# A change to a kernel

A Trainium2 kernel in raw Bass. Each change is traced through the code before it is run; then its result is given, and at the end why.

## The inputs

From the reference program:

~~~python
D_MODEL = 2048
BATCH = 1
SEQ = 256
DEPTH = 1
DEC_BATCH = 8
DEC_SEQ = 8
PAST_LEN = 2048
PAGE_SIZE = 128
E_A = D_MODEL // 2
HA = 4
DA = E_A // HA
CHUNK = 128
HB = 4
E_B = D_MODEL // 2
DV = E_B // HB
DK = DV // 2
K_B = HB * DK
GATE_RANK = 16
GATE_TAU = 16.0
GLA_CHUNK = 16
PLE_DIM = 256
EPS = 1e-6
SPLIT_SIZES = (E_A, E_A, E_A, K_B, K_B, E_B, E_B, GATE_RANK, D_MODEL, D_MODEL)
N_IN = sum(SPLIT_SIZES)
kernel_name = "hybrid_gmlp_gla_gated_merge_step"
_drawn_inputs = setup_inputs
def setup_inputs(seed: int = 0) -> dict:
    key = jax.random.key(seed)
    ks = jax.random.split(key, 20)
    f32 = jnp.float32
    nrm = lambda k, shape, scale: jax.random.normal(k, shape, f32) * scale
    return {
        "x_prompt": nrm(ks[0], (BATCH, SEQ, D_MODEL), 1.0),
        "x_sample": nrm(ks[1], (DEC_BATCH, DEC_SEQ, D_MODEL), 1.0),
        "p_prompt": nrm(ks[2], (DEPTH, BATCH, SEQ, PLE_DIM), 1.0),
        "p_sample": nrm(ks[3], (DEPTH, DEC_BATCH, DEC_SEQ, PLE_DIM), 1.0),
        "state_gla": nrm(ks[4], (DEPTH, DEC_BATCH, HB, DK, DV), 0.5),
        "g_pre": 1.0 + nrm(ks[5], (DEPTH, D_MODEL), 0.05),
        "w_in": nrm(ks[6], (DEPTH, D_MODEL, N_IN), D_MODEL ** -0.5),
        "g_v": 1.0 + nrm(ks[7], (DEPTH, E_A), 0.05),
        "w_s": nrm(ks[8], (DEPTH, HA, CHUNK, CHUNK), CHUNK ** -0.5),
        "b_s": 1.0 + nrm(ks[9], (DEPTH, HA, CHUNK), 0.1),
        "w_a2": nrm(ks[10], (DEPTH, GATE_RANK, K_B), GATE_RANK ** -0.5),
        "b_a": nrm(ks[11], (DEPTH, K_B), 0.1),
        "g_o": 1.0 + nrm(ks[12], (DEPTH, HB, DV), 0.05),
        "w_pa": nrm(ks[13], (DEPTH, E_A, D_MODEL), E_A ** -0.5),
        "w_pb": nrm(ks[14], (DEPTH, E_B, D_MODEL), E_B ** -0.5),
        "w_o": nrm(ks[15], (DEPTH, D_MODEL, D_MODEL), D_MODEL ** -0.5),
        "g_post": 1.0 + nrm(ks[16], (DEPTH, D_MODEL), 0.05),
        "w_pg": nrm(ks[17], (DEPTH, D_MODEL, D_MODEL), D_MODEL ** -0.5),
        "w_pe": nrm(ks[18], (DEPTH, PLE_DIM, D_MODEL), PLE_DIM ** -0.5),
    }
def setup_inputs(seed=0):
    import zlib
    import numpy as np
    out = dict(_drawn_inputs(seed))
    spreads = {}
    factors = {}
    for name, (base, spread) in spreads.items():
        noise = np.random.default_rng([zlib.crc32(name.encode()), seed]).standard_normal(out[name].shape)
        drawn = base * np.exp(spread * noise) if base else spread * noise
        out[name] = __import__('jax').numpy.asarray(drawn.astype(out[name].dtype))
    for name, factor in factors.items():
        out[name] = (out[name] * factor).astype(out[name].dtype)
    return out
~~~

## The kernel

This version passes the check below. Parts that the changes do not touch are left out, as marked.

~~~python
from contextlib import ExitStack, contextmanager
import concourse.bass as bass
import numpy as np
from concourse import mybir
F32, F32R, I32 = mybir.dt.float32, mybir.dt.float32r, mybir.dt.int32
ACT = mybir.ActivationFunctionType
ALU = mybir.AluOpType
P = 128
D = 2048
SEQ, CHUNK = 256, 128
DEC_B, DEC_L = 8, 8
DEC = DEC_B * DEC_L
T = SEQ + DEC
EA = EB = D // 2
HA, HB = 4, 4
WAVE = 4
DV, DK = EB // HB, EB // HB // 2
RANK, TAU, EPS = 16, 16.0, 1e-6
PLE = 256
KX = D // P
KE = EA // P
UK = 8
BLK = 32
NBLK = SEQ // BLK
MID = BLK // 2 - 1
GRP = BLK // DEC_L
S_K = 0
S_Q = S_K + HB
S_V = S_Q + HB
S_ZB = S_V + KE
S_VA = S_ZB + KE
S_ZA = S_VA + KE
S_U = S_ZA + KE
S_GATE = S_U + KE
S_WO = S_GATE + 3 * KX
S_PE = S_WO + KX
S_PG = S_PE + 2
STEPS = S_PG + KX
UNITS = 2 * STEPS
C_GPRE, C_GV, C_GO, C_BA, C_GPOST, C_PARAMS = 0, KX, KX + KE, KX + 2 * KE, KX + 2 * KE + HB, 2 * KX + 2 * KE + HB
C_ID, C_ONE, C_ATT, C_ATS, C_RESET = 0, P, 2 * P, 3 * P, 3 * P + DEC
C_LOWER = C_RESET + T
C_CONSTS = C_LOWER + 1
class Tally:
    def __init__(self, sem, value=0):
        self.sem, self.base, self.k = sem, value, 0
    @property
    def value(self):
        return self.base + self.k
    def up(self, ins):
        ins.then_inc(self.sem, 1)
        self.k += 1
    def next(self, eng, n=1):
        self.k += n
        eng.wait_ge(self.sem, self.value)
@contextmanager
def repeat(eng, n, per):
    starts = {t: t.value for t in per}
    with eng.Fori(0, n) as i:
        for t, by in per.items():
            t.base, t.k = starts[t] + by * i, 0
        yield i
        for t, by in per.items():
            assert t.k == by, (t.sem, t.k, by)
    for t, by in per.items():
        t.base, t.k = starts[t] + by * n, 0
def build(nc, A, O):
    ctx = ExitStack()
    with ctx:
        XC = 8
        XB = KX // XC
        def sem(name):
            return ctx.enter_context(nc.semaphore(name))
        KB = 1024
        start = -(-nc.sbuf_base // 64) * 64
        SMALL = 19 * KB + 256 + 512 + 32
        total = 188 * KB + SMALL
        ctx.enter_context(nc.sbuf_tensor("arena", [P, (total + start - nc.sbuf_base + 3) // 4 + 1], F32))
        def at(name, off, shape, dtype=F32):
            assert off + int(np.prod(shape[1:])) * 4 <= total, name
            return nc.alloc_sbuf_tensor_at(name, shape, dtype, offset=start + off)
        W0, XG0, M0, Y0, X0, C0 = 0, 48 * KB, 88 * KB, 128 * KB, 168 * KB, 188 * KB
        TB = T * 4
# ... lines 84 to 119 left out
        q_x = at("q_among_zeros", M0 + 7 * slot, [P, HB, DEC_B, BLK])
        oq = at("o_old_states", M0 + 5 * slot + 2 * TB, [P, DEC_B // GRP, DV])
        za_gate = at("za_gate", M0, [P, KE, T])
        va_t = at("va_tokens", Y0 + 28 * KB, [P, 2, EA])
# ... lines 124 to 132 left out
        mlo = at("m_lo", M0 + 20 * KB, [P, KX, T], F32R)
        vx_t = at("v_stacked_rows", Y0, [P, DEC_B, DV], F32R)
        kx_t = at("k_stacked_rows", Y0 + 8 * KB, [P, DEC_B, DK], F32R)
        v_ts = at("v_tokens_dec", Y0 + 12 * KB, [DEC, EB])
        att_s = at("att_dec", Y0 + 16 * KB, [DEC, HB, DEC])
# ... lines 138 to 144 left out
        AK_PARTS = ((0, 0, HB, ak_hi_0), (1, 0, HB // 2, ak_hi_1[0]), (1, HB // 2, HB, ak_hi_1[1]))
        ak_lo = at("att_and_kd_lo", Y0 + 28 * KB, [P, 2, HB, SEQ + DK], F32R)
        wr_raw = at("w_alr_raw", Y0 + 23 * KB, [P, KX, BLK])
        wr = at("w_alr_scaled", Y0 + 25 * KB, [P, KX, BLK])
        places = [at(f"state_dec{n}", o, [P, HB, DV]) for n, o in
                  enumerate((M0 + 4 * slot, M0, M0 + 4 * KB, Y0 + 17 * KB, Y0 + 24 * KB, M0 + 6 * slot))]
        s0 = [places[n] for n in (0, 1, 2, 4, 3, 5, 0, 4)]
# ... lines 152 to 175 left out
        def col(c, i):
            return par[:, c + i:c + i + 1]
        def new_tokens(x):
            return x[:, :, SEQ:T].rearrange("p h (b t) -> p b h t", t=DEC_L)
        bank = [ctx.enter_context(nc.psum_tensor(f"bank{b}", [P, 512], F32)) for b in range(8)]
        VT_STEPS = {S_V + 5: (0, 4), S_V + 7: (4, 2), S_ZB: (6, 2), S_ZB + 2: (8, 8), S_ZB + 5: (16, 8), S_ZB + 6: (24, 8)}
        KT_STEPS = {S_ZB + 3: (0, 8), S_ZB + 4: (8, 8)}
        OP_BANKS = (0, 2, 3, 4, 5, 6, 7, 1)
        PE_BANKS = ((4, 5, 6, 7), (0, 1, 2, 3), (4, 5, 6, 7), (0, 1, 2, 3))
        VAT_STEPS = (0, 0, 0, 0, 4, 4, 4, 4, 0, 3, 5, 5, 3)
        O_NORM = S_ZA + 5
        D64, D128, DDEC = NBLK, NBLK + 4, NBLK + 5
        PG_BANKS = (4, 5, 6, 7)
        SP_BANKS = (2, 3, 5, 6, 7, 4, 2, 3)
        Q_BANKS = (6, 7, 0, 1)
        NORM_BANK = 3
# ... lines 192 to 230 left out
        oq_done, oq_copied = sem("o_old_states_done"), sem("o_old_states_copied")
        kv_done, st_ready = sem("kv_done"), sem("st_ready")
        o_done, o_copied = sem("o_done"), sem("o_copied")
        ws_masked = sem("ws_masked")
# ... lines 235 to 254 left out
        r_rows = nc.dram_tensor("r_rows", (HB, T), F32, kind="Internal").ap()
        v_rows = nc.dram_tensor("v_rows", (DEC_B, 2, 2, DEC_L, EB), F32, kind="Internal").ap()
        k_rows = nc.dram_tensor("k_rows", (DEC_B, 2, 2, DEC_L, HB * DK), F32, kind="Internal").ap()
        block = ctx.enter_context(nc.Block())
        @block.sync
        def _(sp):
            def load_x(c):
                sp.dma_start(x_sb[:, XB * c:XB * c + XB, :], A["x_t"][:, XB * c:XB * c + XB, :])\
                  .then_inc(x_loaded[c], 16)
            def load_unit(u):
                sp.dma_start(raw[:, u % 4], A["w_units"][u]).then_inc(raw_loaded[u % 4], 16)
# ... lines 266 to 268 left out
            for k in (2, 3):
                half = slice(WAVE * (k % 2), WAVE * (k % 2) + WAVE)
                sp.dma_start(x_sb[:, k:k + 1, :], A["x_t"][:, k:k + 1, :]).then_inc(x_third if k == 2 else x_loaded[1], 16)
                sp.dma_start(raw[:, 1, half], A["w_units"][1][:, half]).then_inc(w_third if k == 2 else raw_loaded[1], 16)
# ... lines 273 to 284 left out
            def store_part(part, twin):
                sp.dma_start(v_rows[:, twin, part], v_parts[:, part, :].bitcast(F32)).then_inc(rows_stored, 16)
                sp.dma_start(k_rows[:, part, twin], k_parts[:, part, :].bitcast(F32)).then_inc(rows_stored, 16)
            def load_rows(h):
                rows = slice(BLK * h, BLK * h + BLK)
                sp.dma_start(vx_t[rows, :, :].bitcast(F32), v_rows[:, :, :, :, DV * h:DV * h + DV]
                             .rearrange("b m n t v -> (m n t) b v")).then_inc(rows_loaded, 16)
                sp.dma_start(kx_t[rows, :, :].bitcast(F32), k_rows[:, :, :, :, DK * h:DK * h + DK]
                             .rearrange("b m n t v -> (m n t) b v")).then_inc(rows_loaded, 16)
            turn = (S_ZB + 6) // 2
# ... lines 295 to 316 left out
        def _(act):
            sig_t, m_full_t, out_t = Tally(sig_done), Tally(m_full), Tally(out_ready)
            def copy_o_and_state(i):
                act.wait_ge(op_done, i + 1)
                act.activation(o_sb[:, i, 0:SEQ], bank[OP_BANKS[i]][:, 0:SEQ], ACT.Copy).then_inc(op_copied, 1)
                act.activation(st[:, i, :], bank[OP_BANKS[i]][:, SEQ:SEQ + DK], ACT.Copy).then_inc(op_copied, 1)
            def split_hi(s, i=None, halves=(0, 1)):
                for half in halves:
                    q = 2 * (s % 2) + half
                    turn = 16 * ((s + 2) // 2 + 1)
                    used = 2 * (s + 2) + half - 3
                    act.wait_ge(raw_loaded[q], turn if i is None else 16 * i + turn)
                    act.wait_ge(units_used, used if i is None else 4 * i + used)
                    act.activation(whi[:, q], raw[:, q], ACT.Copy).then_inc(hi_ready, 1)
# ... lines 331 to 357 left out
            def root(n, out, x):
                act.wait_ge(var_ready, n)
                act.activation(out, x, ACT.Sqrt).then_inc(r_ready, 1)
# ... lines 361 to 382 left out
            def sigmoid(s):
                act.wait_ge(acc_read, s + 1)
                sig_t.up(act.activation(sig[:, s % 2, :], tmp[:, s % 2, :], ACT.Sigmoid))
            def load_s0(b):
                act.dma_start(s0[b][:], A["s0"][b].rearrange("h d v -> d h v")).then_inc(s0_loaded[b], 16)
            def finish(b):
                act.wait_ge(st_ready, HB * (b + 1))
                act.dma_start(O["st_dec"][b].rearrange("h d v -> d h v"), s0[b][:]).then_inc(s0_stored[b], 16)
            def round_v(n):
                act.wait_ge(vt_ready, 16 * (n + 1))
                act.activation(v_hi[:, 4 * n:4 * n + 4],
                               v_t[:, :, 512 * n:512 * n + 512].rearrange("p c (i f) -> p i c f", f=P), ACT.Copy)\
                   .then_inc(vp_hi, 1)
            def round_att_and_kd(lo, hi):
                for c, h0, h1, x in AK_PARTS:
                    act.activation(x[:, :, max(lo - P * c, 0):hi - P * c], ak[:, c, h0:h1, max(lo, P * c):hi], ACT.Copy)\
                       .then_inc(ak_rounded, 1)
# ... lines 400 to 467 left out
            for b, s in enumerate(range(S_ZA, S_U)):
                if b == 0:
                    act.wait_ge(oq_done, DEC_B)
                    for g in range(2):
                        act.activation(oq[:, g, :], bank[2 + g][:, 0:DV], ACT.Copy).then_inc(oq_copied, 1)
                split_hi(s)
                if b == 0:
# ... lines 475 to 548 left out
            def round_h(k):
                act.wait_ge(h_full, k + 1)
                act.activation(mhi[:, k, :], h_sb[:, k, :], ACT.Copy).then_inc(h_rounded, 1)
# ... lines 552 to 572 left out
            def last_gate(s, b, i=None, used=None, at_=None):
                used = used or 2 * s + 2
                if s >= S_PG + 2:
                    n = S_PE + s - S_PG - 1
                    act.wait_ge(acc_read, n if i is None else 2 * i + n)
                act.wait_ge(units_used, used if i is None else 4 * i + used)
                sig_t.up(act.activation(sig[:, b, :], bank[at_ or b][:, 0:T], ACT.Sigmoid))
            def store(j):
                out_t.next(act)
                act.dma_start(O["y"][:, j, :], pe_out[:, j, :]).then_inc(out_stored, 16)
# ... lines 583 to 600 left out
        def _(dve):
# ... lines 602 to 605 left out
            out_t = Tally(out_ready)
            st_t = Tally(st_ready)
            def then(ins):
                own.up(ins)
                dve.wait_ge(dve_own, own.value)
            def low(q, ready, used):
                dve.wait_ge(hi_ready, ready)
                dve.wait_ge(units_used, used)
                dve.tensor_tensor(wlo[:, q], raw[:, q], whi[:, q].bitcast(F32), ALU.subtract).then_inc(lo_ready, 1)
            def split_lo(s, i=None):
                for half in range(2):
                    u = 2 * (s + 2) + half
                    low(2 * (s % 2) + half, *((u + 1, u - 3) if i is None else (4 * i + (u + 1), 4 * i + (u - 3))))
            def sums(s, i=None, by=4):
                dve.wait_ge(units_used, 2 * s + 2 if i is None else by * i + (2 * s + 2))
            def variance(out, src, n):
                then(dve.tensor_scalar(out, src, 1.0 / n, EPS, ALU.mult, ALU.add))
                dve.reciprocal(out, out).then_inc(var_ready, 1)
            dve.wait_ge(par_loaded, 16)
            def add_squares(c):
                dve.wait_ge(squared, c + 1)
                then(dve.tensor_tensor(squares[:, 0:2, :], squares[:, 0:2, :], squares[:, 2 * c:2 * c + 2, :], ALU.add))
# ... lines 628 to 660 left out
            def add_in_parts(parts, total, x, y):
                own.up(dve.tensor_tensor(parts[:, 0, :], x, y, ALU.add))
                then(dve.tensor_tensor(total, x, y, ALU.add))
                return dve.tensor_tensor(parts[:, 1, :], total, parts[:, 0, :].bitcast(F32), ALU.subtract)
# ... lines 665 to 668 left out
            def spans():
                prompt = [x[:, :, 0:SEQ].rearrange("p h (c t) -> p h c t", t=BLK) for x in (cum, q_mid, k_dec)]
                dec = [x[:, :, SEQ:T].rearrange("p h (c t) -> p h c t", t=DEC_L) for x in (cum, k_dec)]
                mid = prompt[0][:, :, :, MID:MID + 1].to_broadcast([P, HB, NBLK, BLK])
                end = prompt[0][:, :, :, BLK - 1:BLK].to_broadcast([P, HB, NBLK, BLK])
                end_d = dec[0][:, :, :, DEC_L - 1:DEC_L].to_broadcast([P, HB, DEC_B, DEC_L])
                dve.tensor_tensor(prompt[1], prompt[0], mid, ALU.subtract).then_inc(spans_ready, 1)
                dve.tensor_copy(q_mid[:, :, SEQ:T], cum[:, :, SEQ:T]).then_inc(spans_ready, 1)
                dve.tensor_tensor(prompt[2], end, prompt[0], ALU.subtract).then_inc(spans_ready, 1)
                dve.tensor_tensor(dec[1], end_d, dec[0], ALU.subtract).then_inc(spans_ready, 1)
# ... lines 679 to 716 left out
            def keep_decays():
                dve.wait_ge(exps_ready, 1)
                then(dve.tensor_copy(decays[:, :, 0:NBLK], ends))
                then(dve.tensor_tensor(decays[:, :, D64:D64 + 4], decays[:, :, 0:NBLK:2], decays[:, :, 1:NBLK:2], ALU.mult))
                own.up(dve.tensor_tensor(decays[:, :, D128:D128 + 1], decays[:, :, D64 + 2:D64 + 3],
                                         decays[:, :, D64 + 3:D64 + 4], ALU.mult))
                then(dve.tensor_copy(decays[:, :, DDEC:DDEC + DEC_B], ends_d))
            blk_k = k_dec[:, :, 0:SEQ].rearrange("p h (c t) -> p h c t", t=BLK)
            blk_q = q_dec[:, :, 0:SEQ].rearrange("p h (c t) -> p h c t", t=BLK)
            def decayed(out, x, d0, d1=None, step=1, positions=BLK):
                if d0 is None:
                    return dve.tensor_copy(out, x)
                n = 1 if d1 is None else len(range(d0, d1, step))
                by = decays[:, :, d0:(d0 + 1 if d1 is None else d1):step]
                if n == 1:
                    return dve.tensor_tensor(out, x, by.to_broadcast([P, HB, positions]), ALU.mult)
                by = by.rearrange("p h (c o) -> p h c o", o=1).to_broadcast([P, HB, n, positions])
                return dve.tensor_tensor(out, x, by, ALU.mult)
            def gla_inputs(t):
                if t == 1:
                    keep_decays()
                    then(dve.tensor_tensor(q_dec[:], q_dec[:], q_sb[:], ALU.mult))
                elif t == 2:
                    dve.wait_ge(exps_ready, 2)
                    dve.tensor_tensor(k_mid[:], k_mid[:], k_sb[:], ALU.mult).then_inc(gla_in, 1)
                    own.up(decayed(q_64[:, :, :, 0:BLK], blk_q[:, :, 2::4, :], None))
                    then(decayed(q_64[:, :, :, BLK:2 * BLK], blk_q[:, :, 3::4, :], 2, NBLK, 4))
                elif t == 3:
                    dve.wait_ge(exps_ready, 4)
                    dve.tensor_tensor(q_mid[:], q_mid[:], q_sb[:], ALU.mult).then_inc(gla_in, 1)
                    own.up(decayed(q_128[:, :, 0:BLK], blk_q[:, :, 4, :], None))
                    own.up(decayed(q_128[:, :, BLK:2 * BLK], blk_q[:, :, 5, :], 4))
                    then(decayed(q_128[:, :, 2 * BLK:P], q_64[:, :, 1, :], D64 + 2, positions=64))
                elif t == 4:
                    then(dve.tensor_tensor(k_dec[:], k_dec[:], k_sb[:], ALU.mult))
                    own.up(decayed(k_64[:, :, :, 0:BLK], blk_k[:, :, 0::4, :], 1, NBLK, 4))
                    then(decayed(k_64[:, :, :, BLK:2 * BLK], blk_k[:, :, 1::4, :], None))
                elif t == 5:
                    own.up(decayed(k_128[:, :, 0:2 * BLK], k_64[:, :, 0, :], D64 + 1, positions=64))
                    own.up(decayed(k_128[:, :, 2 * BLK:3 * BLK], blk_k[:, :, 2, :], 3))
                    own.up(decayed(k_128[:, :, 3 * BLK:P], blk_k[:, :, 3, :], None))
                    dve.wait_ge(dve_own, own.value)
                    decayed(k_256[:, :, 0:P], k_128[:], D128, positions=P).then_inc(gla_in, 1)
                elif t == 6:
                    decayed(k_256[:, :, P:P + 64], k_64[:, :, 1, :], D64 + 3, positions=64).then_inc(gla_in, 1)
                    decayed(k_256[:, :, P + 64:P + 96], blk_k[:, :, 6, :], 7).then_inc(gla_in, 1)
                    dve.tensor_copy(k_256[:, :, P + 96:SEQ], blk_k[:, :, 7, :]).then_inc(gla_in, 1)
            def k_dec_to_tokens(n):
                ct, pf = n // 4, n % 4
                rows, to = slice(BLK * ct, BLK * ct + BLK), slice(BLK * pf, BLK * pf + BLK)
                dve.transpose(k_ts[rows, :].rearrange("p (h f) -> p h f", f=DK)[:, :, to],
                              k_dec[to, :, SEQ + BLK * ct:SEQ + BLK * ct + BLK]).then_inc(kts_ready, 1)
            def v_dec_to_tokens(n):
                ct, pf = n // 4, n % 4
                rows, to = slice(BLK * ct, BLK * ct + BLK), slice(BLK * pf, BLK * pf + BLK)
                dve.transpose(v_ts[rows, :].rearrange("p (i f) -> p i f", f=P)[:, :, to],
                              v_sb[to, :, SEQ + BLK * ct:SEQ + BLK * ct + BLK]).then_inc(vts_ready, 1)
            def v_to_tokens(n):
                tiles, ct, pf = slice(4 * (n // 16), 4 * (n // 16) + 4), n // 4 % 4, n % 4
                rows, to = slice(BLK * ct, BLK * ct + BLK), slice(BLK * pf, BLK * pf + BLK)
                dve.transpose(v_t[rows, :, :].rearrange("p c (i f) -> p i c f", f=P)[:, tiles, :, to],
                              v_sb[to, tiles, 0:SEQ].rearrange("p i (c q t) -> p i c q t", c=2, t=BLK)[:, :, :, ct, :])\
                   .then_inc(vt_ready, 1)
            def some_v_to_tokens(s):
                if s in VT_STEPS:
                    first, n = VT_STEPS[s]
                    dve.wait_ge(acc_read, S_V + 4 if first + n <= 16 else S_V + KE)
                    for m in range(first, first + n):
                        v_to_tokens(m)
            for t, s in enumerate(range(S_V, S_ZB)):
                split_lo(s)
                sums(s)
                acc_t.up(dve.tensor_tensor(v_sb[:, t, :], bank[s % 2][:, 0:T], r, ALU.mult))
                if t == 0:
                    spans()
                else:
                    gla_inputs(t - 1)
                if t >= 6:
                    dve.wait_ge(dve_own, own.value)
                    for n in range(4 * (t - 6), 4 * (t - 6) + 4):
                        k_dec_to_tokens(n)
                some_v_to_tokens(s)
            def gate_input(s, n):
                sums(s)
                if n >= 2:
                    dve.wait_ge(gate_ready, n - 1)
                acc_t.up(dve.tensor_tensor(tmp[:, s % 2, :], bank[s % 2][:, 0:T], r, ALU.mult))
            def k_to_tokens(n):
                ct, pf = n // 4, n % 4
                rows, to = slice(BLK * ct, BLK * ct + BLK), slice(BLK * pf, BLK * pf + BLK)
                dve.transpose(ak[rows, :, :, SEQ:SEQ + DK].rearrange("p c h f -> p h c f")[:, :, :, to],
                              k_256[to, :, :].rearrange("p h (c q t) -> p h c q t", c=2, t=BLK)[:, :, :, ct, :])\
                   .then_inc(kdt_ready, 1)
            for t, s in enumerate(range(S_ZB, S_VA)):
                split_lo(s)
                gate_input(s, t)
                if t == 0:
                    dve.wait_ge(att_zeroed, 3)
                    dve.wait_ge(att_done, 1)
                    for c in range(2):
                        for g in range(4):
                            b0, b1 = BLK * g, BLK * g + BLK
                            mask = con[b0:b1, C_ATT + b0:C_ATT + b1].bitcast(I32).unsqueeze(1).to_broadcast([BLK, HB, BLK])
                            last = dve.copy_predicated(ak[b0:b1, c, :, P * c + b0:P * c + b1], mask,
                                                       bank[4][b0:b1, P * c:P * c + P]
                                                       .rearrange("p (h t) -> p h t", h=HB))
                        last.then_inc(att_masked, 1)
                    for h in range(HB):
                        r0 = DEC * (h % 2)
                        last = dve.copy_predicated(att_s[:, h, :], con[r0:r0 + DEC, C_ATS:C_ATS + DEC].bitcast(I32),
                                                   bank[3][r0:r0 + DEC, DEC * (h // 2):DEC * (h // 2) + DEC])
                    last.then_inc(att_masked, 1)
                if t == 1:
                    dve.wait_ge(acc_read, S_V + KE)
                    for n in range(2 * (P // BLK)):
                        v_dec_to_tokens(n)
                some_v_to_tokens(s)
                if s in KT_STEPS:
                    first, n = KT_STEPS[s]
                    dve.wait_ge(gla_in, 6)
                    for m in range(first, first + n):
                        k_to_tokens(m)
            def new_state(b):
                dve.wait_ge(kv_done, b + 1)
                dve.wait_ge(oq_done, b + 1)
                for h in range(HB):
                    kv = bank[4 + h][:, DV * (b % 2):DV * (b % 2) + DV]
                    st_t.up(dve.scalar_tensor_tensor(s0[b][:, h, :], s0[b][:, h, :],
                                                     decays[:, h, DDEC + b:DDEC + b + 1], kv, ALU.mult, ALU.add))
            def va_to_tokens(n):
                tiles = slice(4 * (n // 16), 4 * (n // 16) + 4)
                pf, ct = n // 4 % 4, n % 4
                rows, to = slice(BLK * pf, BLK * pf + BLK), slice(BLK * ct, BLK * ct + BLK)
                x = va_sb[rows, tiles, 0:SEQ].rearrange("p i (c t) -> p i c t", t=BLK)[:, :, ct::4, :]
                dst = va_t[to, :, :].rearrange("p c (i f) -> p i c f", f=P)
                dve.transpose(dst[:, tiles, :, rows], x).then_inc(vat_ready, 1)
            def some_to_tokens(step):
                if VAT_STEPS[step]:
                    dve.wait_ge(acc_read, S_VA + (4 if step < KE else KE))
                for n in range(sum(VAT_STEPS[:step]), sum(VAT_STEPS[:step + 1])):
                    va_to_tokens(n)
            for c, s in enumerate(range(S_VA, S_ZA)):
                if c >= 2:
                    new_state(c - 2)
                some_to_tokens(c)
                split_lo(s)
                sums(s)
                acc_t.up(dve.tensor_tensor(va_sb[:, c, :], bank[s % 2][:, 0:T], r, ALU.mult))
            cv_s = cv[:].rearrange("p i (b s) -> p i b s", s=DEC_L)
            sum_s = sp_sb[:, :, SEQ:T].rearrange("p i (b t) -> p i b t", t=DEC_L)
            part_s = sp_part[:].rearrange("p i (b t) -> p i b t", t=DEC_L)
            def spatial_dec(positions):
                for n in positions:
                    x = cv_s[:, :, :, n:n + 1].to_broadcast([P, KE, DEC_B, DEC_L - n])
                    w = wb[:, n, :, n:].unsqueeze(2).to_broadcast([P, KE, DEC_B, DEC_L - n])
                    if n == 0:
                        then(dve.tensor_tensor(sum_s, x, w, ALU.mult))
                    else:
                        then(dve.tensor_tensor(part_s[:, :, :, n:], x, w, ALU.mult))
                        then(dve.tensor_tensor(sum_s[:, :, :, n:], sum_s[:, :, :, n:], part_s[:, :, :, n:], ALU.add))
            for b, s in enumerate(range(S_ZA, S_U)):
                if b < 2:
                    new_state(DEC_B - 2 + b)
                if b < 5:
                    some_to_tokens(KE + b)
                split_lo(s)
                if b == 0:
                    dve.wait_ge(sum_done, 2)
                    variance(tmp[:, 2, 0:DEC + 2], bank[2][:, 0:DEC + 2], EA)
                gate_input(s, KE + b)
                if s == O_NORM:
                    dve.wait_ge(sum_done, 3)
                    variance(r_heads[:, :], bank[4][:, 0:T], DV)
                if b == 1:
                    dve.wait_ge(r_ready, 2)
                    then(dve.tensor_tensor(cv[:], va_sb[:, :, SEQ:T], tmp[:, 2, 0:DEC].unsqueeze(1).to_broadcast([P, KE, DEC]),
                                           ALU.mult))
                    dve.tensor_tensor(cv[:], cv[:], par[:, C_GV:C_GV + KE].unsqueeze(2).to_broadcast([P, KE, DEC]), ALU.mult)\
                       .then_inc(va_normed, 1)
                if b >= 4:
                    dve.wait_ge(sp_done, b // 2 - 1)
                    for c in range(2):
                        i = 2 * (b - 4) + c
                        h = i // 2
                        dve.scalar_tensor_tensor(sp_sb[:, i, 0:SEQ].rearrange("p (c t) -> p c t", t=CHUNK),
                                                 bank[SP_BANKS[i]][:, 0:SEQ].rearrange("p (c t) -> p c t", t=CHUNK), col(C_GV, i),
                                                 bs[:, h:h + 1, :].to_broadcast([P, 2, CHUNK]), ALU.mult, ALU.add)\
                           .then_inc(sp_read, 1)
                if b == 4:
                    dve.wait_ge(va_normed, 1)
                    dve.wait_ge(wb_loaded, 16)
                    spatial_dec(range(0, 3))
                if b == 5:
                    spatial_dec(range(3, 5))
                if b == 6:
                    spatial_dec(range(5, DEC_L))
                    dve.tensor_tensor(sum_s, sum_s, wb[:, DEC_L].unsqueeze(2).to_broadcast([P, KE, DEC_B, DEC_L]), ALU.add)\
                       .then_inc(sp_dec_ready, 1)
            def y_low(j):
                dve.wait_ge(y_rounded, 2 * j + 1)
                dve.tensor_tensor(ylo[0][:, j, :], tmp[:, 2 + j % 2, :], yhi[0][:, j, :].bitcast(F32), ALU.subtract)\
                   .then_inc(y_split, 1)
                dve.wait_ge(y_rounded, 2 * j + 2)
                dve.scalar_tensor_tensor(ylo[1][:, j, :], o_sb[:, j, :], col(C_GO, j), yhi[1][:, j, :].bitcast(F32),
                                         ALU.mult, ALU.subtract).then_inc(y_split, 1)
            dve.wait_ge(gate_ready, 2 * KE)
            dve.wait_ge(samples_gated, 1)
            for j, s in enumerate(range(S_U, S_GATE)):
                split_lo(s)
                sums(s)
                if j >= 2:
                    dve.wait_ge(y_full, j - 1)
                acc_t.up(dve.tensor_tensor(tmp[:, j % 2, :], bank[s % 2][:, 0:T], r, ALU.mult))
                dve.wait_ge(branch_gated, j + 1)
                if j >= 2:
                    dve.wait_ge(y_split, 2 * j - 2)
                dve.wait_ge(acc_read, acc_t.value)
                dve.tensor_tensor(tmp[:, 2 + j % 2, :], tmp[:, j % 2, :], za_gate[:, j, :], ALU.mult).then_inc(y_full, 1)
                if j:
                    y_low(j - 1)
            y_low(KE - 1)
            dve.wait_ge(y_full, KE)
            dve.wait_ge(y_split, 2 * KE)
            with repeat(dve, KX // 2, {acc_t: 6, sig_t: 4, own: 2, m_full_t: 2, m_round_t: 2}) as i:
                for b in range(2):
                    for g in range(3):
                        n = 3 * b + g
                        for half in range(2):
                            u = 2 * (S_GATE + n + 2) + half
                            low(2 * (n % 2) + half, 12 * i + (u + 1), 12 * i + (u - 3))
                        sums(S_GATE + n, i, 12)
                        if g < 2:
                            acc_t.up(dve.tensor_tensor(tmp[:, g, :], bank[n % 2][:, 0:T], r, ALU.mult))
                    sig_t.next(dve, 2)
                    own.up(dve.tensor_tensor(tmp[:, 2, :], bank[2][:, 0:T], sig[:, 0, :], ALU.mult))
                    acc_t.up(dve.tensor_tensor(tmp[:, 3, :], bank[3][:, 0:T], sig[:, 1, :], ALU.mult))
                    dve.wait_ge(acc_read, acc_t.value)
                    m_full_t.up(dve.tensor_tensor(tmp[:, 2, :], tmp[:, 2, :], tmp[:, 3, :], ALU.add))
                    m_round_t.next(dve)
                    dve.tensor_tensor(mlo[:, 2 * i + b, :], tmp[:, 2, :], mhi[:, 2 * i + b, :].bitcast(F32),
                                      ALU.subtract).then_inc(m_split, 1)
# ... lines 958 to 985 left out
            def h_norm(k):
                dve.scalar_tensor_tensor(mo_sb[:, k, :], mo_sb[:, k, :], col(C_GPOST, k), r, ALU.mult, ALU.mult)\
                   .then_inc(hn_ready, 1)
            def h_add(k):
                if k % 4 == 0:
                    dve.wait_ge(xr_loaded[k // 4], 16)
                dve.wait_ge(hn_ready, k + 1)
                dve.tensor_tensor(h_sb[:, k, :], h_sb[:, k, :], mo_sb[:, k, :], ALU.add).then_inc(h_full, 1)
            def h_low(k):
                dve.wait_ge(h_rounded, k + 1)
                dve.tensor_tensor(mlo[:, k, :], h_sb[:, k, :], mhi[:, k, :].bitcast(F32), ALU.subtract)\
                   .then_inc(h_split, 1)
# ... lines 998 to 1015 left out
            def output(j, b, pe_j=None):
                sig_t.next(dve)
                acc_t.up(dve.tensor_tensor(tmp[:, b, :], sig[:, b, :], pe_out[:, j, :] if pe_j is None else pe_j, ALU.mult))
                dve.wait_ge(acc_read, acc_t.value)
                out_t.up(dve.tensor_tensor(pe_out[:, j, :], tmp[:, b, :], h_sb[:, j, :], ALU.add))
                dve.wait_ge(out_ready, out_t.value)
# ... lines 1022 to 1035 left out
            def then(ins):
                own.up(ins)
                pool.wait_ge(pool_own, own.value)
# ... lines 1039 to 1053 left out
            def gate(n, out):
                pool.wait_ge(sig_done, n + 1)
                pool.tensor_tensor(out, tmp[:, n % 2, :], sig[:, n % 2, :], ALU.mult).then_inc(gate_ready, 1)
            def split_v(first, n):
                pool.wait_ge(vp_hi, first // 4 + 1)
                x = v_t[:, :, P * first:P * (first + n)].rearrange("p c (i f) -> p c i f", f=P)
                lo = v_lo[:, :, P * first:P * (first + n)].rearrange("p c (i f) -> p c i f", f=P)
                hi = v_hi[:, first:first + n].rearrange("p i c f -> p c i f")
                pool.tensor_tensor(lo, x, hi.bitcast(F32), ALU.subtract).then_inc(vp_lo, 1)
            def split_att_and_kd(n, lo, hi):
                for m, (c, h0, h1, x) in enumerate(AK_PARTS):
                    pool.wait_ge(ak_rounded, n + m + 1)
                    a, b = max(lo, P * c), hi
                    pool.tensor_tensor(ak_lo[:, c, h0:h1, a:b], ak[:, c, h0:h1, a:b],
                                       x[:, :, a - P * c:b - P * c].bitcast(F32), ALU.subtract).then_inc(ak_split, 1)
# ... lines 1069 to 1127 left out
        def _(pe):
            def product(acc, q, hi, lo, k0, first, last, used=True, wait_k=None):
                for k in range(UK):
                    if wait_k is not None:
                        pe.wait_ge(wait_k, k0 + k + 1)
                    h, l = whi[:, q, k, :], wlo[:, q, k, :]
                    pe.matmul(acc, h, hi[:, k0 + k, :], start=first and k == 0, stop=False)
                    pe.matmul(acc, h, lo[:, k0 + k, :], start=False, stop=False)
                    m = pe.matmul(acc, l, hi[:, k0 + k, :], start=False, stop=last and k == UK - 1)
                m.then_inc(units_used, 1)
            def ready(u, i=None, by=4):
                pe.wait_ge(lo_ready, u + 1 if i is None else by * i + (u + 1))
            def step(s, hi, lo, i=None, by=2, free=None, wait_k=None, acc=None):
                if free is not False:
                    n = s - 1 if free is None else free
                    pe.wait_ge(acc_read, n if i is None else by * i + n)
                acc = acc or bank[s % 2]
                for half in range(2):
                    ready(2 * s + half, i, 2 * by)
                    product(acc[:, 0:T], 2 * (s % 2) + half, hi, lo, UK * half, half == 0, half == 1,
                            wait_k=wait_k)
            def sum_parts(acc, parts):
                pe.matmul(acc, ones_r[:], parts[:, 0, :], start=True, stop=False)
                return pe.matmul(acc, ones_r[:], parts[:, 1, :], start=False, stop=True)
            def sum_partitions(acc, x):
                return pe.matmul(acc, ones, x, start=True, stop=True)
            def three(acc, h, l, hi, lo, first, last):
                pe.matmul(acc, h, hi, start=first, stop=False)
                pe.matmul(acc, h, lo, start=False, stop=False)
                return pe.matmul(acc, l, hi, start=False, stop=last)
            pe.wait_ge(att_zeroed, 1)
            for n in range(5):
                pe.matmul(bank[7][:, 0:2 * P].rearrange("p (h t) -> p h t", h=2), ak[:, 1, 0, P:SEQ], ak[:, 1, 0:2, P:SEQ],
                          start=True, stop=True)
            def rank_parts():
                groups = P // BLK
                for k0 in range(0, KX, groups):
                    for g in range(groups):
                        m = pe.matmul(bank[4][BLK * g:BLK * (g + 1), 0:T], wr[:, k0 + g, :], x_sb[:, k0 + g, :],
                                      start=k0 == 0, stop=k0 == KX - groups)
                return m
            for c in range(XC):
                for k in (2 * c, 2 * c + 1):
                    blocks = range(WAVE * (k % 2), WAVE * (k % 2) + WAVE)
                    if k == 0:
                        pe.wait_ge(x_first_rounded, 1)
                    else:
                        pe.wait_ge(x_rounded, k)
                    if k in (0, 2):
                        pe.wait_ge(hi_half, c + 1)
                    else:
                        pe.wait_ge(hi_ready, c + 1)
                    for n, w in enumerate(blocks):
                        pe.matmul(bank[n][:, 0:T], whi[:, c % 4, w, :], xhi[:, k, :], start=k == 0, stop=False)
                    pe.wait_ge(x_split, k + 1)
                    for n, w in enumerate(blocks):
                        pe.matmul(bank[n][:, 0:T], whi[:, c % 4, w, :], xlo[:, k, :], start=False, stop=False)
                    if k in (0, 2):
                        pe.wait_ge(lo_half, c + 1)
                    else:
                        pe.wait_ge(lo_ready, c + 1)
                    for n, w in enumerate(blocks):
                        m = pe.matmul(bank[n][:, 0:T], wlo[:, c % 4, w, :], xhi[:, k, :], start=False, stop=k == KX - 1)
                m.then_inc(units_used, 1)
            pe.wait_ge(alrw_ready, 1)
            rank_parts().then_inc(alr_done, 1)
            pe.wait_ge(consts_loaded, 16 * 4)
            pe.wait_ge(sq_ready, 1)
            pe.wait_ge(ones_set, 1)
            sum_parts(bank[5][:, 0:T], sq_parts).then_inc(sum_done, 1)
            for s in range(S_Q, S_V):
                n = s - S_Q
                if n < 2:
                    step(s, xhi, xlo, acc=bank[Q_BANKS[n]], free=False)
                else:
                    step(s, xhi, xlo, acc=bank[Q_BANKS[n]], free=S_Q)
                if n == 1:
                    pe.wait_ge(alr_ready, 1)
                    pe.wait_ge(wa_split, 1)
                    pe.wait_ge(acc_read, S_Q)
                    for h in range(HB):
                        for w in (wa_hi, wa_lo):
                            m = pe.matmul(bank[2 + h][:, 0:T], w[:, DK * h:DK * h + DK], alr_hl[:, :], start=w is wa_hi,
                                          stop=w is wa_lo)
                    m.then_inc(logits_done, 1)
            with repeat(pe, KE // 2, {}) as i:
                for b in range(2):
                    step(S_V + b, xhi, xlo, i)
            def o_and_state(i):
                h, dv = i // 2, slice(P * i, P * i + P)
                for c in range(2):
                    acc = bank[OP_BANKS[i]][:, P * c:SEQ + DK]
                    x_hi = ak_hi_1[h // 2][:, h % 2, :] if c else ak_hi_0[:, h, :]
                    x_lo = ak_lo[:, c, h, P * c:SEQ + DK]
                    pe.matmul(acc, v_hi[:, i, c, :], x_hi, start=c == 0, stop=False, skip_group_check=True)
                    pe.matmul(acc, v_hi[:, i, c, :], x_lo, start=False, stop=False, skip_group_check=True)
                    m = pe.matmul(acc, v_lo[:, c, dv], x_hi, start=False, stop=c == 1, skip_group_check=True)
                m.then_inc(op_done, 1)
            for t, s in enumerate(range(S_ZB, S_VA)):
                step(s, xhi, xlo)
                if t == 0:
                    pe.wait_ge(gla_in, 6)
                    for h in range(HB):
                        pe.matmul(bank[2][:, P * h:P * h + P], k_128[:, h, :], q_128[:, h, :], start=True, stop=True)
                    for h in range(HB):
                        for c in range(2):
                            pe.matmul(bank[7][64 * c:64 * c + 64, 64 * h:64 * h + 64], k_64[:, h, c, :], q_64[:, h, c, :],
                                      start=True, stop=True)
                    for h in range(HB):
                        r0 = DEC * (h % 2)
                        pe.matmul(bank[3][r0:r0 + DEC, DEC * (h // 2):DEC * (h // 2) + DEC], k_mid[:, h, SEQ:T],
                                  q_mid[:, h, SEQ:T], start=True, stop=True)
                    for h in range(HB):
                        for g in range(4):
                            t0 = P * (g % 2) + 2 * BLK * (g // 2)
                            pe.matmul(bank[6][BLK * g:BLK * g + BLK, BLK * h:BLK * h + BLK], k_dec[:, h, t0:t0 + BLK],
                                      q_dec[:, h, t0 + BLK:t0 + 2 * BLK], start=True, stop=True)
                    for c in range(2):
                        for h in range(HB):
                            for g in range(4):
                                t0, c0 = P * c + BLK * g, P * c + BLK * h
                                m = pe.matmul(bank[4][BLK * g:BLK * g + BLK, c0:c0 + BLK], k_mid[:, h, t0:t0 + BLK],
                                              q_mid[:, h, t0:t0 + BLK], start=True, stop=True)
                    m.then_inc(att_done, 1)
                if t == 7:
                    pe.wait_ge(ak_split, 6)
                    pe.wait_ge(acc_read, S_VA - 1)
                    for i in range(KE):
                        if i in (0, 4, 6):
                            pe.wait_ge(vp_lo, {0: 1, 4: 2, 6: 3}[i])
                        if i == KE - 1:
                            pe.wait_ge(acc_read, S_VA)
                        o_and_state(i)
            def sequences(b0):
                for b in (b0, b0 + 1):
                    for h in range(HB):
                        rows = slice(BLK * h, BLK * h + BLK)
                        m = pe.matmul(bank[4 + h][:, DV * (b % 2):DV * (b % 2) + DV], kx_t[rows, b, :], vx_t[rows, b, :],
                                      start=True, stop=True)
                    m.then_inc(kv_done, 1)
                if b0 == 0:
                    for g in range(2):
                        for h in range(HB):
                            pe.matmul(bank[2 + g][BLK * h:BLK * h + BLK, 0:DV],
                                      att_s[BLK * g:BLK * g + BLK, h, BLK * g:BLK * g + BLK],
                                      v_ts[BLK * g:BLK * g + BLK, DV * h:DV * h + DV], start=True, stop=False,
                                      skip_group_check=True)
                for b in (b0, b0 + 1):
                    pe.wait_ge(s0_loaded[b], 16)
                    for h in range(HB):
                        m = pe.matmul(bank[2 + b // GRP][BLK * h:BLK * h + BLK, 0:DV], q_x[:, h, b, :],
                                      s0[b][:, h, :], start=False, stop=b % GRP == GRP - 1, skip_group_check=True)
                    m.then_inc(oq_done, 1)
            for c, s in enumerate(range(S_VA, S_ZA)):
                if c < 2:
                    pe.wait_ge(op_copied, 2 * KE if c else 2)
                step(s, xhi, xlo)
                if c == 1:
                    pe.wait_ge(rows_loaded, 16 * 2 * HB)
                    pe.wait_ge(vts_ready, 2 * (P // BLK))
                    pe.wait_ge(q_ready, GRP)
                if c % 2:
                    if c > 1:
                        pe.wait_ge(st_ready, HB * (c - 1))
                    sequences(c - 1)
            for b, s in enumerate(range(S_ZA, S_U)):
                step(s, xhi, xlo)
                if b == 0:
                    pe.wait_ge(sq_ready, 2)
                    pe.wait_ge(oq_copied, 2)
                    sum_partitions(bank[2][:, 0:DEC], v_sum[:, SEQ:T])
                    for t in range(2):
                        m = pe.matmul(bank[2][:, DEC + t:DEC + t + 1], v_sum[:, P * t:P * t + P], ones[:, 0:1], start=True,
                                      stop=True)
                    m.then_inc(sum_done, 1)
                    for i in range(2):
                        for g in range(2):
                            m = pe.transpose(bank[3][:, P * (2 * i + g):P * (2 * i + g) + P], oq[:, g, P * i:P * i + P], ident)
                    m.then_inc(o_done, 1)
                if b == 4:
                    pe.wait_ge(o_squared, HB)
                    pe.wait_ge(st_ready, HB * DEC_B)
                    for h in range(HB):
                        m = pe.matmul(bank[4][BLK * h:BLK * h + BLK, 0:T], ones[:, 0:BLK], o_sum[:, h, :], start=True,
                                      stop=True)
                    m.then_inc(sum_done, 1)
                if b in (4, 6):
                    if b == 4:
                        pe.wait_ge(vat_ready, sum(VAT_STEPS))
                        pe.wait_ge(ws_scaled, 2)
                        pe.wait_ge(o_copied, 2)
                    else:
                        pe.wait_ge(sp_read, 2)
                        pe.wait_ge(var_ready, 3)
                    for i in range(2 * (b - 4), 2 * (b - 4) + 4):
                        for t in range(2):
                            m = pe.matmul(bank[SP_BANKS[i]][:, P * t:P * t + P], va_t[:, t, P * i:P * i + P],
                                          (wst if t else ws_0)[:, i // 2, :], start=True, stop=True)
                    m.then_inc(sp_done, 1)
            for j, s in enumerate(range(S_U, S_GATE)):
                step(s, xhi, xlo)
            with repeat(pe, KX // 2, {}) as i:
                for b in range(2):
                    for g in range(2):
                        step(S_GATE + 3 * b + g, xhi, xlo, i, 6)
                    s = S_GATE + 3 * b + 2
                    pe.wait_ge(y_split, 2 * KE)
                    pe.wait_ge(acc_read, 6 * i + (s - 1))
                    for half in range(2):
                        ready(2 * s + half, i, 12)
                        product(bank[2 + half][:, 0:T], 2 * (s % 2) + half, yhi[half], ylo[half], 0, True, True)
            step(S_WO, mhi, mlo, wait_k=m_split)
            step(S_WO + 1, mhi, mlo)
            with repeat(pe, KX // 2 - 1, {}) as i:
                for b in range(2):
                    step(S_WO + 2 + b, mhi, mlo, i)
            pe.wait_ge(p_split, 1)
            for n in range(4):
                if n == 1:
                    pe.wait_ge(acc_read, S_PE)
                ready(2 * S_PE + n)
                for c in range(4 if n < 3 else 3):
                    if n == 0 and c == 3:
                        pe.wait_ge(sum_last, 1)
                        pe.wait_ge(ones_set, 1)
                        sum_parts(bank[NORM_BANK][:, 0:T], last_parts).then_inc(sum_done, 1)
                    if n >= 2:
                        pe.wait_ge(pe_read, 4 * (n - 2) + c + 1)
                    if n == 1 and PE_BANKS[n][c] == NORM_BANK:
                        pe.wait_ge(last_sum_read, 1)
                    for k in range(PLE // P):
                        m = three(bank[PE_BANKS[n][c]][:, 0:T], whi[:, n, 2 * c + k, :], wlo[:, n, 2 * c + k, :],
                                  p_hi[:, k, :], p_lo[:, k, :], k == 0, k == PLE // P - 1)
                m.then_inc(units_used, 1)
            for c in range(KX // 2):
                for k in (2 * c, 2 * c + 1):
                    w = range(WAVE * (k % 2), WAVE * (k % 2) + WAVE)
                    pe.wait_ge(h_rounded, k + 1)
                    pe.wait_ge(hi_ready, 2 * S_PG + c + 1)
                    for n in range(WAVE):
                        if k == 0:
                            pe.wait_ge(pe_read, 9 + n)
                        pe.matmul(bank[PG_BANKS[n]][:, 0:T], whi[:, c % 4, w[n], :], mhi[:, k, :], start=k == 0, stop=False)
                    pe.wait_ge(h_split, k + 1)
                    for n in range(WAVE):
                        pe.matmul(bank[PG_BANKS[n]][:, 0:T], whi[:, c % 4, w[n], :], mlo[:, k, :], start=False, stop=False)
                    pe.wait_ge(lo_ready, 2 * S_PG + c + 1)
                    for n in range(WAVE):
                        m = pe.matmul(bank[PG_BANKS[n]][:, 0:T], wlo[:, c % 4, w[n], :], mhi[:, k, :], start=False,
                                      stop=k == KX - 1)
                m.then_inc(units_used, 1)
            pe.wait_ge(pe_read, 15)
            for b in range(2):
                step(S_PG + WAVE + b, mhi, mlo, free=False)
            with repeat(pe, KX // 2 - 3, {}) as i:
                for b in range(2):
                    step(S_PG + WAVE + 2 + b, mhi, mlo, i, free=S_PE + WAVE + 1 + b)
            pe.wait_ge(last_kept, 2)
            for k in range(PLE // P):
                m = three(bank[2][:, 0:T], last_hi[:, k, :], last_lo[:, k, :], p_hi[:, k, :], p_lo[:, k, :], k == 0,
                          k == PLE // P - 1)
            m.then_inc(last_done, 1)
def columns():
    sizes = (EA, EA, EA, HB * DK, HB * DK, EB, EB, RANK, D, D)
    u, va, za, q, k, vb, zb, lr, ma, mb = np.cumsum((0,) + sizes[:-1]).tolist()
    order = [s + P * i for s, n in ((k, HB), (q, HB), (vb, KE), (zb, KE), (va, KE), (za, KE), (u, KE)) for i in range(n)]
    return order, lr, ma, mb
def constants():
    c = np.zeros((P, C_CONSTS), np.float32)
    c[:, C_ID:C_ID + P] = np.eye(P)
    c[:, C_ONE:C_ONE + P] = 1
    s, t = np.mgrid[0:P, 0:P]
    c[:, C_ATT:C_ATT + P] = (s // BLK == t // BLK) & (t >= s)
    s, t = np.mgrid[0:DEC, 0:DEC]
    c[:, C_ATS:C_ATS + DEC] = np.tile((s // DEC_L == t // DEC_L) & (t >= s), (P // DEC, 1))
    c[:, C_RESET:C_RESET + T] = 1
    c[:, C_RESET:C_RESET + SEQ:BLK] = 0
    c[:, C_RESET + SEQ:C_RESET + T:DEC_L] = 0
    c[:, C_LOWER] = np.where(np.arange(P) % BLK < RANK, 0, -1)
    return c
def kernel(**inputs):
# ... lines 1409 to 1412 left out
    def tokens_last(prompt, sample):
        x = np.concatenate([prompt.reshape(SEQ, -1), sample.reshape(DEC, -1)])
        return np.ascontiguousarray(x.reshape(T, -1, P).transpose(2, 1, 0))
# ... lines 1416 to 1419 left out
    def add(w, c):
        for k in range(0, w.shape[0], UK * P):
            units[at[0]] = w[k:k + UK * P, c:c + P].reshape(UK, P, P).transpose(1, 0, 2)
            at[0] += 1
    def add_wave(w, cols):
        for u in range(KX // 2):
            rows = w[2 * u * P:2 * (u + 1) * P].reshape(2, P, -1)
            for k in range(2):
                for n, c in enumerate(cols):
                    units[at[0], :, WAVE * k + n] = rows[k][:, c:c + P]
            at[0] += 1
    add_wave(w_in, order[:WAVE])
# ... lines 1432 to 1463 left out
    }
    outs = {"y": (P, KX, T), "st_prompt": (KE, P, DK), "st_dec": (DEC_B, HB, DK, DV), "cv": (KE, P, DEC)}
    nc = _bacc.Bacc("TRN2", target_bir_lowering=False, num_devices=1)
    A = {n: nc.dram_tensor(f"in_{n}", v.shape, F32, kind="ExternalInput").ap() for n, v in arrays.items()}
    O = {n: nc.dram_tensor(f"out_{n}", s, F32, kind="ExternalOutput").ap() for n, s in outs.items()}
# ... lines 1469 to 1471 left out
    return (
        y[:SEQ].reshape(1, SEQ, D),
        y[SEQ:].reshape(DEC_B, DEC_L, D),
        got["out_st_prompt"].reshape(HB, DV, DK).transpose(0, 2, 1)[None, None],
        got["out_st_dec"][None],
        got["out_cv"].transpose(2, 0, 1).reshape(1, DEC_B, DEC_L, EA),
    )
~~~

## The check

Each version is built for the chip and then run in the instruction-level simulator with its race detector on. The run must end, and the outputs must be finite and agree with the reference within bounds. A version can fail by a data race, a semaphore race, a deadlock, NaN or inf, wrong values, a read of memory that it has not written, or a refusal by the build. The simulator fills memory that was never written with NaN and refuses most reads of bytes that still belong to an earlier tile.

## Change 1, to the kernel above

~~~diff
--- before.py
+++ after.py
@@ -837,8 +837,8 @@
                     for m in range(first, first + n):
                         k_to_tokens(m)
             def new_state(b):
-                dve.wait_ge(kv_done, b + 1)
                 dve.wait_ge(oq_done, b + 1)
+                dve.wait_ge(kv_done, b - b % 2 + 2)
                 for h in range(HB):
                     kv = bank[4 + h][:, DV * (b % 2):DV * (b % 2) + DV]
                     st_t.up(dve.scalar_tensor_tensor(s0[b][:, h, :], s0[b][:, h, :],
@@ -1259,12 +1259,6 @@
                             pe.wait_ge(acc_read, S_VA)
                         o_and_state(i)
             def sequences(b0):
-                for b in (b0, b0 + 1):
-                    for h in range(HB):
-                        rows = slice(BLK * h, BLK * h + BLK)
-                        m = pe.matmul(bank[4 + h][:, DV * (b % 2):DV * (b % 2) + DV], kx_t[rows, b, :], vx_t[rows, b, :],
-                                      start=True, stop=True)
-                    m.then_inc(kv_done, 1)
                 if b0 == 0:
                     for g in range(2):
                         for h in range(HB):
@@ -1278,6 +1272,14 @@
                         m = pe.matmul(bank[2 + b // GRP][BLK * h:BLK * h + BLK, 0:DV], q_x[:, h, b, :],
                                       s0[b][:, h, :], start=False, stop=b % GRP == GRP - 1, skip_group_check=True)
                     m.then_inc(oq_done, 1)
+                if b0:
+                    pe.wait_ge(st_ready, HB * b0)
+                for b in (b0, b0 + 1):
+                    for h in range(HB):
+                        rows = slice(BLK * h, BLK * h + BLK)
+                        m = pe.matmul(bank[4 + h][:, DV * (b % 2):DV * (b % 2) + DV], kx_t[rows, b, :], vx_t[rows, b, :],
+                                      start=True, stop=True)
+                    m.then_inc(kv_done, 1)
             for c, s in enumerate(range(S_VA, S_ZA)):
                 if c < 2:
                     pe.wait_ge(op_copied, 2 * KE if c else 2)
@@ -1287,8 +1289,6 @@
                     pe.wait_ge(vts_ready, 2 * (P // BLK))
                     pe.wait_ge(q_ready, GRP)
                 if c % 2:
-                    if c > 1:
-                        pe.wait_ge(st_ready, HB * (c - 1))
                     sequences(c - 1)
             for b, s in enumerate(range(S_ZA, S_U)):
                 step(s, xhi, xlo)
~~~

### Trace

1. Hunks in order.
 - `new_state`: the `oq_done` wait now comes first, and the `kv_done` threshold changes from `b + 1` to `b - b % 2 + 2`. It reads banks 4–7 and writes `s0[b]`.
 - `sequences`: the kv matmuls (banks 4–7, operands `kx_t`, `vx_t`) leave the front.
 - `sequences`: they return after the oq matmuls (banks 2–3), behind `if b0: pe.wait_ge(st_ready, HB * b0)`.
 - Caller: `if c > 1: pe.wait_ge(st_ready, HB * (c - 1))` is removed.

2. Threshold by hand: b=0,1 give 2; b=2,3 give 4; b=4,5 give 6; b=6,7 give 8. The PE adds one per b on the h=3 matmul, eight in all, so every value is reachable and no other printed increment touches `kv_done`. The Trainium skill's TensorE page says matmuls complete in program order, so the h=3 increment covers h=0..2.

3. Can the DVE read bank 4+h for b=0 while the PE writes its other half for b=1? The PSUM page raises a collision by bank and quadrant, not by column. Formerly `oq_done` came after both kv products and covered this. Now oq no longer implies kv, but `kv_done >= 2` is met only after both halves are written. For b=2 the value 4 does the same. The rounded threshold closes it.

4. Can the next pair overwrite kv before it is read? sequences(2), at c=3, waits `st_ready` 8: four increments from new_state(0) and four from new_state(1). sequences(4) waits 16 and sequences(6) waits 24. The removed expression `HB * (c - 1)` at c=3,5,7 gives 8, 16, 24, the same numbers. At b0=0 neither version waits on `st_ready`; banks 4–7 last held `o_and_state` results, and `pe.wait_ge(op_copied, 2 * KE if c else 2)` at c=1 asks for 16, all copied.

5. The oq matmuls now run before the `st_ready` wait. What did that wait protect for them? They write banks 2 and 3 and read `q_x` and `s0[b]`. The DVE's in-place update touches `s0[b]` only after `oq_done >= b + 1`. Reused places are s0[6] on s0[0] and s0[7] on s0[3]; each read has `pe.wait_ge(s0_loaded[b], 16)` first. A reload has its own semaphore per b, and `finish` reads after `st_ready`. Ordering of the old place's store and reload lies in ACT lines left out and is not altered here. Banks 2 and 3 are read by ACT only after `oq_done` reaches `DEC_B`.

6. Accumulation: the `att_s` matmuls with `start=True` still precede every oq matmul, and the last oq of each group of four has `stop`. kv uses other banks, so its `start=True` clears no bits of banks 2–3. Banks 4–7 are single start/stop products. Results are unaffected by the new order.

7. Does the circle DVE–PE close? First trip: the PE at c=1 runs its step, then oq(0,1), then kv(0,1). The DVE reaches new_state(0) at c=2 after accumulating c=1. Middle: the PE at c=3 needs 8; the DVE gives new_state(1) at c=3 before `sums(S_VA+3)`, whose product the PE issued before sequences(2). Last: at c=7 the PE needs 24, supplied by new_state(5) at c=7; the DVE then takes new_state(6) at S_ZA b=0 on `kv_done` 8. No cycle on these two engines.

8. New dependency: new_state(even b) now needs oq(b+1), hence `s0_loaded[b+1]`. s0[7] reuses s0[3]; its reload needs `finish(3)`, `st_ready` 16, from kv pair 2,3 issued at c=3. That is earlier than c=7. Whether ACT issues `load_s0(7)` behind `finish(6)` lies in lines left out; nothing in the printed reuse calls for it.

9. `oq_done` = 8 no longer implies all kv reads of `kx_t` and `vx_t` are finished. Printed followers: ACT copies oq into the M0 region, not Y0; the PE reuses bank 4 only after `st_ready` 32, and banks 5–7 after that point too. The DVE runs new_state(7) at b=1, before its own later writes. Any reuse of Y0 keyed on `oq_done` by a load would be in omitted lines.

10. No fault found on the printed lines. The riskiest access is the DVE's read of banks 4–7 beside the PE's second half, closed by `dve.wait_ge(kv_done, b - b % 2 + 2)`, with `st_ready` `HB * b0` on the return side. The forecast is a pass, with the omitted Y0 reuse and ACT load order as the remaining doubt.

Verdict before the run: it passes the check (chance of passing: 82 in 100).

### Result

The version passed the check. It also gave the right result on a Trainium2 chip.

## Why change 1 passed

A near version failed with a data race:

~~~text
PsumBankConflict: PSUM bank conflict (core 0): DVE READ(bank4) and the earlier PE WRITE(bank4) both use PSUM bank 4, partitions 0-31, and nothing orders them: the earlier instruction is PE instruction #1412 and engine DVE is only synchronized with PE instructions through #1411.
Prior Instruction I-4028 :  PE Matmult out=[dt.float32@bank4_set+256:[[512, 128], [1, 256]]] in=[dt.float32r@v_stacked_rows_98_set+256:[[2048, 32], [1, 256]], dt.float32r@k_stacked_rows_99_set+128:[[1024, 32], [1, 128]]] start_tensor_calc=True stop_tensor_calc=True tile_size=(32, 128) tile_position=(0, 0) 
[cut]
~~~

From that version to this one:

~~~diff
--- before.py
+++ after.py
@@ -838,6 +838,6 @@
                         k_to_tokens(m)
             def new_state(b):
-                dve.wait_ge(kv_done, b + 1)
                 dve.wait_ge(oq_done, b + 1)
+                dve.wait_ge(kv_done, b - b % 2 + 2)
                 for h in range(HB):
                     kv = bank[4 + h][:, DV * (b % 2):DV * (b % 2) + DV]
~~~

The change issues the two `kv_done` products after the two `oq_done` products. That removes a guarantee the old order gave for free: when `oq_done` reached `b + 1`, both kv products of the pair had already been issued and completed. For even b, `new_state(b)` reads one half of `bank[4 + h]` while the PE may still be writing the other half for b + 1. The Trainium skill's PSUM page puts the conflict at bank and quadrant, so disjoint columns do not help.

The line that keeps it right is `dve.wait_ge(kv_done, b - b % 2 + 2)`: 2 for b = 0 and 1, 8 for b = 6 and 7. The DVE reads only once both halves are written. In return, `pe.wait_ge(st_ready, HB * b0)` asks for 8, 16 and 24 before the next pair overwrites.

The near version still had `dve.wait_ge(kv_done, b + 1)`. Its message names a DVE read of bank 4 against a PE write at `bank4_set+256`, the half for odd b, with `v_stacked_rows_98_set+256` as operand. `+256` in `vx_t`, with rows of `DV` = 256, is b = 1. The DVE was synchronized through #1411, one PE instruction short of #1412; the read is therefore likely that of `new_state(0)`.

The trace in hindsight. The forecast was right. Step 3 decided it: the rounded threshold replaces the cover that `oq_done` used to give, and the near version's message shows the same pair of accesses.

In step 9, "the PE reuses bank 4 only after `st_ready` 32, and banks 5–7 after that point too" is right for bank 4, reused at b = 4 behind `HB * DEC_B` = 32, and `SP_BANKS` puts banks 5, 6, 7 at the b = 4 and b = 6 products, after it. So it stands.

Steps 5, 8 and 9 left doubts on omitted ACT and load lines; the pass settles them for the simulator, and the separate chip run gave the right result.

To carry over. When PE products that share a PSUM bank are moved behind the increment another engine waits on, check that the reader's remaining wait covers the last write to the whole bank and quadrant, not only to the columns it reads.
